# A change to a kernel

A Trainium2 kernel in Tile for eight cores. Each change is traced through the code before it is run; then its result is given, and at the end why.

## The inputs

From the reference program:

~~~python
D_MODEL = 1024
BATCH = 1
SEQ = 512
DEPTH = 1
CHUNK = 64
PLE_DIM = 256
HEAD_DIM = 64
SWA_HEADS = 8
SWA_KV_HEADS = 2
SWA_GROUP = SWA_HEADS // SWA_KV_HEADS
WINDOW = 128
SWA_BLOCK = WINDOW
FOX_HEADS = 8
FOX_BLOCK = 128
D_FF = 4 * D_MODEL
N_BRANCH = 2
RMS_EPS = 1e-6
SWA_Q = SWA_HEADS * HEAD_DIM
SWA_KV = SWA_KV_HEADS * HEAD_DIM
FOX_W = FOX_HEADS * HEAD_DIM
GATE_W = N_BRANCH * D_MODEL
SPLIT_POINTS = tuple(np.cumsum([SWA_Q, SWA_KV, SWA_KV, FOX_W, FOX_W, FOX_W, FOX_HEADS]).tolist())
D_IN = SPLIT_POINTS[-1] + GATE_W
kernel_name = "hybrid_swa_sink_fox_gated_block"
_drawn_inputs = setup_float32
def setup_float32(seed: int = 0) -> dict:
    key = jax.random.key(0)
    ks = jax.random.split(key, 18)
    def dense(k, fan_in, fan_out):
        return jax.random.normal(k, (DEPTH, fan_in, fan_out), jnp.float32) * fan_in ** -0.5
    def gain(k, shape):
        return 1.0 + 0.02 * jax.random.normal(k, shape, jnp.float32)
    return {
        "x": jax.random.normal(ks[0], (BATCH, SEQ, D_MODEL), jnp.float32),
        "p": jax.random.normal(ks[1], (DEPTH, BATCH, SEQ, PLE_DIM), jnp.float32),
        "g_mix": gain(ks[2], (DEPTH, D_MODEL)),
        "w_in": dense(ks[3], D_MODEL, D_IN),
        "b_forget": 3.0 + 0.5 * jax.random.normal(ks[4], (DEPTH, FOX_HEADS), jnp.float32),
        "swa_sinks": 0.5 * jax.random.normal(ks[5], (DEPTH, SWA_HEADS), jnp.float32),
        "w_br_swa": dense(ks[6], SWA_Q, D_MODEL),
        "w_br_fox": dense(ks[7], FOX_W, D_MODEL),
        "w_mix_out": dense(ks[8], D_MODEL, D_MODEL),
        "g_mlp": gain(ks[9], (DEPTH, D_MODEL)),
        "w_ff1": dense(ks[10], D_MODEL, D_FF),
        "w_ff2": dense(ks[11], D_FF, D_MODEL),
        "g_ple": gain(ks[12], (DEPTH, D_MODEL)),
        "w_ple_gate": dense(ks[13], D_MODEL, D_MODEL),
        "w_ple_proj": dense(ks[14], PLE_DIM, D_MODEL),
        "g_final": gain(ks[15], (D_MODEL,)),
    }
def setup_float32(seed=0):
    import zlib
    import numpy as np
    out = dict(_drawn_inputs(seed))
    spreads = {}
    factors = {'g_mix': 7.913,
     'swa_sinks': 8.0,
     'g_mlp': 9.432,
     'g_ple': 200.0,
     'g_final': 23.847,
     'p': 8.0,
     'w_ple_gate': 8.0,
     'w_ple_proj': 8.0}
    for name, (base, spread) in spreads.items():
        noise = np.random.default_rng([zlib.crc32(name.encode()), seed]).standard_normal(out[name].shape)
        drawn = base * np.exp(spread * noise) if base else spread * noise
        out[name] = __import__('jax').numpy.asarray(drawn.astype(out[name].dtype))
    for name, factor in factors.items():
        out[name] = (out[name] * factor).astype(out[name].dtype)
    return out
def setup_inputs():
    return {k: jnp.asarray(v).astype(jnp.bfloat16) for k, v in setup_float32(0).items()}
~~~

## The kernel

This version passes the check below.

~~~python
import concourse.bass as bass
from concourse import mybir
from concourse.libnrt import PhysicalAddress, get_dma_mask_from_physical, logical_to_physical_core_id
from concourse.masks import make_identity
BF = mybir.dt.bfloat16
F16 = mybir.dt.float16
F32 = mybir.dt.float32
AF = mybir.ActivationFunctionType
ALU = mybir.AluOpType
AX = mybir.AxisListType
ET = mybir.EngineType
ALL8 = ("core_a", "core_b", "hbm")
GROUPS = [list(range(8))]
EPS = 1e-6
NEG = -1e30
LNEXP = "natural_log_exp_and_others"
SIGM = "sigmoid_and_others"
def input_shard_spec():
    return {
        "p": (None, None, ALL8, None),
        "x": (None, ALL8, None),
        "b_forget": (None, ALL8),
        "swa_sinks": (None, ALL8),
        "w_ff1": (None, None, ALL8),
        "w_ff2": (None, ALL8, None),
    }
def kernel(tc, ins, outs):
    nc = tc.nc
    with (
        tc.sbuf_pool(name="sb", bufs=1) as sb,
        tc.sbuf_pool(name="wk", bufs=3) as wk,
        tc.psum_pool(name="ps", bufs=1) as pp,
        tc.manual_schedule(engines={ET.PE, ET.Activation, ET.DVE, ET.SP}),
    ):
        body(tc, nc, ins, outs[0], sb, wk, pp)
def body(tc, nc, ins, out, sb, wk, pp):
    V, S, G, T, D = nc.vector, nc.scalar, nc.gpsimd, nc.tensor, nc.sync
    def psA(name, dt=F32, shape=(128, 512)):
        return pp.tile(list(shape), dt, name=name, tag="A", bufs=4)
    def psB(name, dt=F32, shape=(128, 512)):
        return pp.tile(list(shape), dt, name=name, tag="B", bufs=2)
    def psC(name, dt=F32, shape=(128, 512)):
        return pp.tile(list(shape), dt, name=name, tag="C", bufs=2)
    def after(later, earlier):
        tc.add_manual_dep(later.ins, earlier.ins.name,
                          mybir.DependencyInfo(mybir.DependencyClass.Sync, mybir.DependencyReason.DATA),
                          reason="order of loads")
        return later
    S.preload_act_table_set(LNEXP)
    xo = sb.tile([64, 1024], BF, name="xo")
    S.dma_start(out=xo[:], in_=ins["x"][0])
    graw = sb.tile([8, 4, 128], BF, name="graw")
    gnames = ("g_mix", "g_mlp", "g_ple", "g_final")
    def load_g(i):
        src = ins[gnames[i]][:] if i == 3 else ins[gnames[i]][0]
        return (S if i == 0 else D).dma_start(out=graw[:, i, :], in_=src.rearrange("(k p) -> k p", p=128))
    load_g(0)
    bfo = sb.tile([128, 1], BF, name="bfo")
    S.dma_start(out=bfo[:], in_=ins["b_forget"][:, :].to_broadcast([128, 1]))
    w_in = ins["w_in"][0].rearrange("(k p) n -> p k n", p=128)
    wf8 = sb.tile([128, 8, 8], BF, name="wf8")
    S.dma_start(out=wf8[:], in_=w_in[:, :, 2304:2312])
    wbr = sb.tile([128, 8, 1024], BF, name="wbr", tag="big16")
    def load_br(h):
        D.dma_start(out=wbr[0:64, h:h + 2, :], in_=ins["w_br_swa"][0, h * 64:(h + 2) * 64].rearrange("(h d) n -> d h n", d=64))
        D.dma_start(out=wbr[64:128, h:h + 2, :], in_=ins["w_br_fox"][0, h * 64:(h + 2) * 64].rearrange("(h d) n -> d h n", d=64))
    pid = D.partition_id()
    QA, QB, KA, KB = (sb.tile([128, 512], F16, name=nm) for nm in ("QA", "QB", "KA", "KB"))
    sph = sb.tile([128, 4, 128], F16, name="sph")
    vz = sb.tile([128, 4, 3, 64], F16, name="vz")
    sinkc = sb.tile([128, 1], BF, name="sinkc")
    G.memset(sinkc[:], 0.0)
    wq = sb.tile([128, 8, 128], BF, name="wq")
    wkk = sb.tile([128, 8, 128], BF, name="wkk")
    wv = sb.tile([128, 8, 128], BF, name="wv")
    wf = sb.tile([128, 8, 1], BF, name="wf")
    wg = sb.tile([128, 8, 256], BF, name="wg")
    kv = (pid // 4) * 64
    D.dma_start(out=wq[:, :, 0:64], in_=w_in[:, :, bass.ds(pid * 64, 64)])
    D.dma_start(out=wq[:, :, 64:128], in_=w_in[:, :, bass.ds(pid * 64 + 768, 64)])
    D.dma_start(out=wkk[:, :, 0:64], in_=w_in[:, :, bass.ds(kv + 512, 64)])
    D.dma_start(out=wkk[:, :, 64:128], in_=w_in[:, :, bass.ds(pid * 64 + 1280, 64)])
    zero = sb.tile([128, 512], BF, name="zero")
    V.memset(zero[:], 0.0)
    slopes = sb.tile([128, 8], F32, name="slopes")
    for h in range(8):
        V.memset(slopes[:, h:h + 1], 2.0 ** (-(h + 1)))
    pid_s = S.partition_id()
    myslope = sb.tile([128, 1], F32, name="myslope")
    S.copy(myslope[:], slopes[:, bass.ds(pid_s, 1)])
    onesb = sb.tile([128, 128], BF, name="onesb")
    V.memset(onesb[:], 1.0)
    eps = sb.tile([128, 1], F32, name="eps")
    V.memset(eps[:], EPS)
    ramp = sb.tile([128, 32], BF, name="ramp")
    V.tensor_tensor_scan(ramp[:], onesb[:, 0:32], zero[:, 0:32], 0.0, op0=ALU.add, op1=ALU.add)
    rampT = sb.tile([128, 32], BF, name="rampT")
    V.transpose(rampT[:], ramp[:])
    idb = sb.tile([128, 128], BF, name="idb")
    V.memset(idb[:], 0.0)
    for i in range(4):
        r = slice(32 * i, 32 * i + 32)
        V.tensor_tensor(idb[r, r], ramp[r, :], rampT[r, :], op=ALU.is_equal)
    def warm(n, w=512):
        t = psB("warm")
        for _ in range(n):
            T.matmul(t[:, 0:w], zero[:, 0:128], zero[:, 0:w], start=True, stop=True)
    warm(4)
    xops = [psA("xops", BF, (128, 4, 64)) for _ in range(2)]
    for k in range(8):
        T.transpose(xops[k // 4][:, k % 4, :], xo[:, k * 128:(k + 1) * 128], idb[0:64, 0:64])
    gps = psC("gps", BF, (128, 4, 8))
    gT = sb.tile([128, 32], F32, name="gT")
    T.transpose(gps[:, 0, :], graw[:, 0, :], idb[0:8, 0:8])
    V.tensor_copy(gT[:, 0:8], gps[:, 0, :])
    def gB(i, k0, k1, w=64):
        return gT[:, 8 * i + k0:8 * i + k1].unsqueeze(2).to_broadcast([128, k1 - k0, w])
    def rstd_tail(sp, nm):
        ln = sb.tile([128, 64], F32, name="ln" + nm)
        S.activation(ln[:], sp[:], AF.Ln, bias=eps[:], scale=1.0 / 1024)
        r = sb.tile([128, 64], F32, name="r" + nm)
        S.activation(r[:], ln[:], AF.Exp, scale=-0.5)
        return r
    def stat_mm(sp, sq, k0, k1):
        for k in range(k0, k1):
            T.matmul(sp[:], onesb[:], sq[:, k, :], start=k == 0, stop=k == 7)
    H = ((0, 4), (4, 8))
    PIECES = ((0, 1), (1, 3), (3, 8))
    def norm_mul(nm, hg, r):
        u = []
        for i, (a, b) in enumerate(PIECES):
            t = sb.tile([128, b - a, 64], F16, name=f"{nm}{i}")
            last = V.tensor_tensor(t[:], hg[:, a:b, :], r[:].unsqueeze(1).to_broadcast([128, b - a, 64]), op=ALU.mult)
            u.append(t)
        return u, last
    def gather_u(u, nm, tag):
        res = []
        for i, (a, b) in enumerate(PIECES):
            t = sb.tile([128, b - a, 8, 64], F16, name=f"{nm}{i}", tag=f"{tag}{i}")
            with tc.collective(replica_groups=GROUPS, shared_outs=[t[:]], sems=1, stream=f"{nm}{i}") as cc:
                (recv,) = cc.sems
                inc = cc.remote_dma_broadcast_einops(t[:], u[i][:], remote_sem=recv, repeat="R p k f -> S p k R f")
                cc.wait_inc(recv, inc, acquire=[t[:]])
            res += [t[:, k] for k in range(b - a)]
        return res
    sq1 = sb.tile([128, 8, 64], BF, name="sq1")
    xg = sb.tile([128, 8, 64], F32, name="xg")
    ssp1 = psC("ssp1", F32, (128, 64))
    for i, (a, b) in enumerate(H):
        S.activation(sq1[:, a:b], xops[i][:], AF.Square)
        V.tensor_tensor(xg[:, a:b], xops[i][:], gB(0, a, b), op=ALU.mult)
        if i == 0:
            warm(1, 128)
        stat_mm(ssp1, sq1, a, b)
    r1 = rstd_tail(ssp1, "1")
    S.copy(wf[:], wf8[:, :, bass.ds(pid_s, 1)])
    u1, last_u1 = norm_mul("u1", xg, r1)
    warm(5)
    ua = gather_u(u1, "ua", "ug")
    def load_w(t, ap, k0, k1, dep=None):
        r = ap.rearrange("(k p) n -> p k n", p=128)
        i = D.dma_start(out=t[:, k0:k1, :], in_=r[:, k0:k1, :])
        if dep is not None:
            after(i, dep)
    after(D.dma_start(out=wv[:, :, 0:64], in_=w_in[:, :, bass.ds(kv + 640, 64)]), last_u1)
    D.dma_start(out=wv[:, :, 64:128], in_=w_in[:, :, bass.ds(pid * 64 + 1792, 64)])
    D.dma_start(out=sinkc[0:1, :], in_=ins["swa_sinks"][:, :])
    for i in range(2):
        D.dma_start(out=wg[:, i * 4:i * 4 + 4, :], in_=w_in[:, i * 4:i * 4 + 4, bass.ds(pid * 256 + 2312, 256)])
    for i in range(1, 4):
        load_g(i)
    po = sb.tile([64, 256], BF, name="po")
    D.dma_start(out=po[:], in_=ins["p"][0, 0])
    for h in range(0, 8, 2):
        load_br(h)
    wmix = sb.tile([128, 8, 1024], BF, name="wmix")
    for k in range(0, 6):
        load_w(wmix, ins["w_mix_out"][0], k, k + 1)
    tri = sb.tile([128, 512], F16, name="tri")
    G.memset(tri[:], 1.0)
    G.affine_select(out=tri[:], in_=tri[:], compare_op=ALU.is_ge, fill=0.0, base=0,
                    pattern=[[1, 512]], channel_multiplier=-1)
    cmask = sb.tile([128, 128], BF, name="cmask")
    G.memset(cmask[:], 0.0)
    G.affine_select(out=cmask[:], in_=cmask[:], compare_op=ALU.is_ge, fill=NEG, base=0,
                    pattern=[[-1, 128]], channel_multiplier=1)
    dist = sb.tile([128, 256], F32, name="dist")
    G.iota(dist[:], [[-1, 256]], base=128, channel_multiplier=1, allow_small_or_imprecise_dtypes=True)
    idh = sb.tile([128, 128], F16, name="idh")
    V.tensor_copy(idh[:], idb[:])
    dmask = sb.tile([128, 256], BF, name="dmask")
    V.scalar_tensor_tensor(dmask[:], dist[:], -1.0, dist[:], op0=ALU.mult, op1=ALU.min)
    V.memset(dmask[0:64, 192:256], NEG)
    V.memset(dmask[64:128, 0:64], NEG)
    dslope = sb.tile([128, 128], BF, name="dslope")
    V.tensor_scalar(dslope[:], idb[:], myslope[:], None, op0=ALU.mult)
    losel = sb.tile([64, 1], F32, name="losel")
    V.memset(losel[:], 0.0)
    V.memset(losel[0:2, :], -1.0)
    V.memset(losel[0:1, :], 0.0)
    V.memset(sph[:], 0.0)
    G.memset(QB[0:64, :], 0.0)
    G.memset(QB[0:3, :], 1.0)
    G.memset(QA[64:128, :], 0.0)
    G.memset(KA[64:128, :], 0.0)
    G.memset(vz[:, :, 1, :], 0.0)
    LAND = ((1, 2), (2, 4), (4, 6), (6, 8))
    land = [sb.tile([64, b - a, 1024], BF, name=f"land{a}") for a, b in LAND]
    for t in land:
        G.memset(t[:], 0.0)
    qp = psA("qp")
    kp = psA("kp")
    def qk_mm(w, p, k0, k1):
        for k in range(k0, k1):
            T.matmul(p[:], w[:, k, :], ua[k], start=k == 0, stop=k == 7)
    def f_mm():
        for t in range(4):
            for k in range(8):
                T.matmul(fps[:, t:t + 1], ua[k][:, 2 * t:2 * t + 2, :], wf[:, k, :], start=k == 0, stop=k == 7)
    vps = []
    def v_mm(i):
        p = psB("vps", F32, (128, 2, 128))
        for t in range(2):
            for k in range(8):
                T.matmul(p[:, t, :], ua[k][:, 4 * i + 2 * t:4 * i + 2 * t + 2, :], wv[:, k, :], start=k == 0, stop=k == 7)
        vps.append(p)
    def evac_half(eng, t, p, r, sc=1.0):
        r = slice(64 * r, 64 * r + 64)
        if eng is S:
            S.activation(t[r, :], p[r, :], AF.Copy, scale=sc)
        else:
            V.tensor_scalar(t[r, :], p[r, :], sc, None, op0=ALU.mult)
    fps = psC("fps", F32, (128, 4))
    lf, na, sp = (sb.tile([128, 4], F32, name=nm) for nm in ("lf", "na", "sp"))
    def sp_in():
        V.tensor_scalar(lf[:], fps[:], bfo[:], None, op0=ALU.add)
        V.scalar_tensor_tensor(na[:], lf[:], -1.0, lf[:], op0=ALU.mult, op1=ALU.min)
    def sp_act():
        S.activation(na[:], na[:], AF.Exp)
        S.activation(na[:], na[:], AF.Ln, bias=1.0)
    def sp_hi():
        V.scalar_tensor_tensor(sp[:], lf[:], 0.0, na[:], op0=ALU.min, op1=ALU.subtract)
        V.tensor_scalar(sph[:, :, 0:2], sp[:].unsqueeze(2).to_broadcast([128, 4, 2]), -1.0, None, op0=ALU.mult)
        V.scalar_tensor_tensor(sph[:, :, 2], sp[:], -1.0, sph[:, :, 0], op0=ALU.mult, op1=ALU.subtract)
    def v_out(eng, i):
        (S.copy if eng is S else V.tensor_copy)(vz[:, 2 * i:2 * i + 2, 0:3:2, :],
                                                vps[i][:].rearrange("p t (h d) -> p t h d", h=2))
    cps = psC("cps")
    chi = sb.tile([64, 512], F16, name="chi")
    def dec_mm():
        for t in range(4):
            T.matmul(cps[:, t * 128:512], sph[:, t, :], tri[:, 0:512 - t * 128], start=t == 0, stop=t == 3)
    def c_hi():
        S.copy(chi[:], cps[0:64, :])
    def c_lo():
        V.scalar_tensor_tensor(KB[0:64, :], chi[:], losel[:], cps[0:64, :], op0=ALU.mult, op1=ALU.add)
    oT = psC("oT")
    oS = sb.tile([128, 512], F16, name="oS")
    gsend = sb.tile([128, 2, 512], F16, name="gsend")
    class Unit:
        def __init__(self, half, n):
            self.half, self.n = half, n
            self.kb0 = (n - 1 if n else 0) if half == 0 else 0
            self.nk = n + 1 - self.kb0
            self.w = self.nk * 128
        def scores(self):
            qs = slice(self.n * 128, (self.n + 1) * 128)
            ks = slice(self.kb0 * 128, (self.n + 1) * 128)
            w = self.w
            s = self.s = psA("s")
            if self.half == 0:
                T.matmul(s[:, 0:w], QA[:, qs], KA[:, ks], start=True, stop=False)
                T.matmul(s[:, 0:w], dslope[:], dmask[:, 256 - w:256], start=False, stop=True)
                T.matmul(s[:, w:w + 1], onesb[:], sinkc[:], start=True, stop=True)
                self.we = w + 1
            else:
                T.matmul(s[:, 0:w], QB[:, qs], KB[:, ks], start=True, stop=False)
                T.matmul(s[:, w - 128:w], idb[:], cmask[:], start=False, stop=True)
                self.we = w
        def rmax(self):
            self.nm = wk.tile([128, 1], F32, name="nm", bufs=6)
            V.tensor_reduce(self.nm[:], self.s[:, 0:self.we], axis=AX.X, op=ALU.max, negate=True)
        def exp(self):
            self.P = wk.tile([128, 513], F16, name="P", bufs=6)
            self.rs = wk.tile([128, 1], F32, name="rs", bufs=6)
            S.activation(self.P[:, 0:self.we], self.s[:, 0:self.we], AF.Exp, bias=self.nm[:], accum_out=self.rs[:])
        def diag(self):
            rc = wk.tile([128, 1], F32, name="rc", bufs=6)
            V.reciprocal(rc[:], self.rs[:])
            self.dr = wk.tile([128, 128], F16, name="dr", bufs=6)
            V.tensor_scalar(self.dr[:], idh[:], rc[:], None, op0=ALU.mult)
        def trans(self):
            self.pt = psB("pt")
            for j in range(self.nk):
                T.matmul(self.pt[:, j * 128:(j + 1) * 128], self.P[:, j * 128:(j + 1) * 128], self.dr[:], start=True, stop=True)
        def evac(self, eng):
            self.PT = wk.tile([128, 512], F16, name="PT", bufs=8)
            (S.copy if eng is S else V.tensor_copy)(self.PT[:, 0:self.w], self.pt[:, 0:self.w])
        def pv(self):
            h, n = self.half, self.n
            for j in range(self.nk):
                T.matmul(oT[:, n * 128:(n + 1) * 128], vz[:, self.kb0 + j, h:h + 2, :],
                         self.PT[:, j * 128:(j + 1) * 128], start=False, stop=False, skip_group_check=True)
    gall = sb.tile([128, 2, 8, 64], F16, name="gall")
    def gate_act(b, gp):
        r = S.activation(gsend[:, b, :], gp[:], AF.Sigmoid)
        dst = gall[:, b]
        with tc.collective(replica_groups=GROUPS, shared_outs=[dst], sems=1, stream=f"g{b}") as cc:
            (recv,) = cc.sems
            inc = cc.remote_dma_broadcast_einops(dst, gsend[:, b, :], remote_sem=recv, rearrange="R p (S f) -> S p R f")
            cc.wait_inc(recv, inc, acquire=[dst])
        return r
    A = [Unit(0, n) for n in range(4)]
    B = [Unit(1, n) for n in range(4)]
    T.matmul(oT[:], zero[:, 0:128], zero[:], start=True, stop=False, skip_group_check=True)
    gp = [psC("gp0"), None]
    def gate_part(b, k0, k1):
        if gp[b] is None:
            gp[b] = psA("gp1")
        for k in range(k0, k1):
            T.matmul(gp[b][:], wg[:, k, b * 128:(b + 1) * 128], ua[k], start=k == 0, stop=k == 7)
    qk_mm(wkk, kp, 0, 1)
    qk_mm(wq, qp, 0, 1)
    qk_mm(wq, qp, 1, 3)
    qk_mm(wkk, kp, 1, 3)
    f_mm()
    qk_mm(wkk, kp, 3, 8)
    sp_in()
    sp_act()
    sp_hi()
    qk_mm(wq, qp, 3, 8)
    evac_half(S, KB, kp, 1)
    evac_half(V, KA, kp, 0)
    dec_mm()
    evac_half(S, QA, qp, 0, 0.125)
    evac_half(V, QB, qp, 1, 0.125)
    v_mm(0)
    c_hi()
    c_lo()
    A[3].scores()
    v_out(S, 0)
    A[1].scores()
    A[3].rmax()
    B[2].scores()
    A[1].rmax()
    B[1].scores()
    A[3].exp()
    v_mm(1)
    B[2].rmax()
    A[1].exp()
    B[1].rmax()
    B[2].exp()
    A[3].diag()
    B[3].scores()
    A[1].diag()
    B[1].exp()
    A[2].scores()
    B[2].diag()
    A[1].trans()
    v_out(S, 1)
    gate_part(1, 0, 2)
    B[3].rmax()
    B[2].trans()
    A[1].evac(V)
    A[0].scores()
    B[3].exp()
    gate_part(1, 2, 4)
    B[1].diag()
    A[2].rmax()
    B[2].evac(S)
    B[1].trans()
    B[0].scores()
    B[3].diag()
    A[1].pv()
    A[2].exp()
    gate_part(0, 0, 2)
    B[0].rmax()
    B[1].evac(V)
    B[0].exp()
    B[3].trans()
    A[2].diag()
    A[3].trans()
    A[0].rmax()
    gate_part(0, 2, 4)
    B[3].evac(S)
    A[3].evac(V)
    B[2].pv()
    B[0].diag()
    A[0].exp()
    A[2].trans()
    A[3].pv()
    B[0].trans()
    A[0].diag()
    gate_part(0, 4, 6)
    A[2].evac(S)
    B[0].evac(S)
    A[0].trans()
    A[2].pv()
    B[0].pv()
    B[3].pv()
    A[0].evac(S)
    B[1].pv()
    V.tensor_copy(oS[:, 128:512], oT[:, 128:512])
    gate_part(0, 6, 8)
    A[0].pv()
    S.preload_act_table_set(SIGM)
    last_o = V.tensor_copy(oS[:, 0:128], oT[:, 0:128])
    oall = sb.tile([128, 8, 64], F16, name="oall")
    with tc.collective(replica_groups=GROUPS, shared_outs=[oall[:]], sems=1, stream="o") as cc:
        (recv,) = cc.sems
        inc = cc.remote_dma_broadcast_einops(oall[:], oS[:], remote_sem=recv, rearrange="R p (S f) -> S p R f")
        cc.wait_inc(recv, inc, acquire=[oall[:]])
    last_g = gate_act(0, gp[0])
    gate_part(1, 4, 8)
    last_g = gate_act(1, gp[1])
    S.preload_act_table_set(LNEXP)
    for k in range(6, 8):
        load_w(wmix, ins["w_mix_out"][0], k, k + 1, last_g if k == 6 else None)
    mp = []
    def mp_init(i):
        a, b = H[i]
        p = psB("mp", F32, (128, 4, 64))
        T.matmul(p[:], zero[:, 0:128], zero[:, 0:256], start=True, stop=False, skip_group_check=True)
        for m in range(a, b):
            T.matmul(p[:, m - a, :], xo[:, m * 128:(m + 1) * 128], idb[0:64, 0:64], start=False, stop=False, skip_group_check=True)
        mp.append(p)
    mp_init(0)
    t1 = sb.tile([128, 8, 64], F16, name="t1")
    t2 = sb.tile([128, 8, 64], F16, name="t2")
    mixed = sb.tile([128, 8, 64], F16, name="mixed")
    for a, b in H:
        ya = psA("ya", F32, (128, 4, 64))
        yb = psA("yb", F32, (128, 4, 64))
        for m in range(a, b):
            ms = slice(m * 128, (m + 1) * 128)
            for h in range(8):
                T.matmul(ya[:, m - a, :], wbr[0:64, h, ms], oall[0:64, h, :], start=h == 0, stop=h == 7)
                T.matmul(yb[:, m - a, :], wbr[64:128, h, ms], oall[64:128, h, :], start=h == 0, stop=h == 7)
        def by_core(t):
            return t.rearrange("p (r b) f -> p r b f", b=2)
        gv = gall[:].rearrange("p b r f -> p r b f")
        V.tensor_tensor(by_core(t1[:, a:b]), by_core(ya[:]), gv[:, a // 2:b // 2], op=ALU.mult)
        V.tensor_tensor(by_core(t2[:, a:b]), by_core(yb[:]), gv[:, 4 + a // 2:4 + b // 2], op=ALU.mult)
        V.tensor_tensor(mixed[:, a:b], t1[:, a:b], t2[:, a:b], op=ALU.add)
    def proj64(p, w, src, k0, k1, m0=0, m1=8):
        for m in range(m0, m1):
            for k in range(k0, k1):
                T.matmul(p[:, m - m0, :], w[:, k, m * 128:(m + 1) * 128], src[:, k, :], start=k == k0, stop=k == k1 - 1)
    w1 = sb.tile([128, 8, 512], BF, name="w1")
    for k in range(0, 8, 2):
        load_w(w1, ins["w_ff1"][0], k, k + 2, last_g if k == 0 else None)
    wproj = sb.tile([128, 2, 1024], BF, name="wproj")
    load_w(wproj, ins["w_ple_proj"][0], 0, 2)
    mp_init(1)
    gps = psC("gps2", BF, (128, 3, 8))
    for i in range(3):
        T.transpose(gps[:, i, :], graw[:, 1 + i, :], idb[0:8, 0:8])
    V.tensor_copy(gT[:, 8:32], gps[:])
    pops = psC("pops", BF, (128, 2, 64))
    for k in range(2):
        T.transpose(pops[:, k, :], po[:, k * 128:(k + 1) * 128], idb[0:64, 0:64])
    poT = sb.tile([128, 2, 64], BF, name="poT")
    V.tensor_copy(poT[:], pops[:])
    def mix_mm(i, k0, k1):
        a, b = H[i]
        for m in range(a, b):
            for k in range(k0, k1):
                T.matmul(mp[i][:, m - a, :], wmix[:, k, m * 128:(m + 1) * 128], mixed[:, k, :], start=False, stop=False,
                         skip_group_check=True)
    h1 = sb.tile([128, 8, 64], F32, name="h1")
    hg1 = sb.tile([128, 8, 64], F32, name="hg1")
    sq2 = sb.tile([128, 8, 64], BF, name="sq2")
    ssp2 = psC("ssp2", F32, (128, 64))
    mix_mm(0, 0, 4)
    mix_mm(1, 0, 4)
    mix_mm(0, 4, 8)
    mix_mm(1, 4, 8)
    for i, (a, b) in enumerate(H):
        S.activation(sq2[:, a:b], mp[i][:], AF.Square)
        V.tensor_tensor(hg1[:, a:b], mp[i][:], gB(1, a, b), op=ALU.mult)
        stat_mm(ssp2, sq2, a, b)
    r2 = rstd_tail(ssp2, "2")
    u2, last_u2 = norm_mul("u2", hg1, r2)
    for i, (a, b) in enumerate(H):
        S.copy(h1[:, a:b], mp[i][:])
    ub = gather_u(u2, "ub", "ug")
    w2 = sb.tile([128, 4, 1024], BF, name="w2")
    for k in range(4):
        load_w(w2, ins["w_ff2"][0], k, k + 1, last_u2 if k == 0 else None)
    wple = sb.tile([128, 8, 1024], BF, name="wple", tag="big16")
    for k in range(8):
        load_w(wple, ins["w_ple_gate"][0], k, k + 1)
    pjp = psC("pjp", F32, (128, 8, 64))
    for m in range(8):
        for k in range(2):
            T.matmul(pjp[:, m, :], wproj[:, k, m * 128:(m + 1) * 128], poT[:, k, :], start=k == 0, stop=k == 1)
    pj = sb.tile([128, 8, 64], F32, name="pj")
    S.copy(pj[:], pjp[:])
    warm(2)
    aT = sb.tile([128, 4, 512], F16, name="aT")
    fp = [psA("fp") for _ in range(4)]
    for k0, k1 in ((0, 2), (2, 4)):
        for m in range(4):
            for k in range(k0, k1):
                T.matmul(fp[m][:], w1[:, k, m * 128:(m + 1) * 128], ub[k], start=k == 0, stop=False)
    for m in range(4):
        for k in range(4, 8):
            T.matmul(fp[m][:], w1[:, k, m * 128:(m + 1) * 128], ub[k], start=False, stop=k == 7)
        rl = wk.tile([128, 512], F16, name="rl")
        S.activation(rl[:], fp[m][:], AF.Relu, scale=1.0 / 16)
        V.tensor_tensor(aT[:, m, :], rl[:], rl[:], op=ALU.mult)
    CH = [(0, 2), (2, 4), (4, 6), (6, 7), (7, 8)]
    recvs = []
    h2 = sb.tile([128, 8, 64], F32, name="h2")
    hg2 = sb.tile([128, 8, 64], F32, name="hg2")
    sq3 = sb.tile([128, 8, 64], BF, name="sq3")
    ssp3 = psC("ssp3", F32, (128, 64))
    def ff2_mm(dp, m, k0, k1, t0=0, t1=512):
        for k in range(k0, k1):
            T.matmul(dp[:], w2[:, k, m * 128:(m + 1) * 128], aT[:, k, t0:t1], start=k == 0, stop=k == 3)
    def ff2_chunk(c):
        a, b = CH[c]
        n = b - a
        ds_ = wk.tile([128, n, 512], F16, name=f"ds{n}", bufs=3 if n == 2 else 2)
        if c == 4:
            for i, (f, t0) in enumerate(((V.tensor_copy, 0), (S.copy, 256))):
                dp = psA("dp", F32, (128, 256))
                ff2_mm(dp, a, 0, 4, t0, t0 + 256)
                f(ds_[:, 0, t0:t0 + 256], dp[:])
        elif c == 0:
            dps = [psA("dp") for _ in range(2)]
            for k0, k1 in ((0, 3), (3, 4)):
                for m in range(2):
                    ff2_mm(dps[m], m, k0, k1)
            V.tensor_copy(ds_[:, 0, :], dps[0][:])
            S.copy(ds_[:, 1, :], dps[1][:])
        else:
            for m in range(a, b):
                dp = psA("dp")
                ff2_mm(dp, m, 0, 4)
                if m % 2 or m == 6:
                    S.copy(ds_[:, m - a, :], dp[:])
                else:
                    V.tensor_copy(ds_[:, m - a, :], dp[:])
        dr_ = wk.tile([128, 8, n, 64], F16, name=f"drr{n}", bufs=3 if n == 2 else 2)
        with tc.collective(replica_groups=GROUPS, shared_outs=[dr_[:]], sems=1, stream=f"d{c}") as cc:
            (recv,) = cc.sems
            inc = cc.remote_dma_broadcast_einops(dr_[:], ds_[:], remote_sem=recv, rearrange="R p m (S f) -> S p R m f")
            cc.wait_inc(recv, inc, acquire=[dr_[:]])
        recvs.append(dr_)
    def sum_chunk(c):
        a, b = CH[c]
        sp2 = psB("sp2", F32, (128, b - a, 64))
        for r in range(8):
            T.matmul(sp2[:], idh[:], recvs[c][:, r, :, :], start=r == 0, stop=r == 7)
        V.scalar_tensor_tensor(h2[:, a:b, :], sp2[:], 256.0, h1[:, a:b, :], op0=ALU.mult, op1=ALU.add)
        S.activation(sq3[:, a:b], h2[:, a:b], AF.Square)
    for c in range(5):
        ff2_chunk(c)
    for c in range(4):
        sum_chunk(c)
    V.tensor_tensor(hg2[:, 0:4], h2[:, 0:4], gB(2, 0, 4), op=ALU.mult)
    sum_chunk(4)
    V.tensor_tensor(hg2[:, 4:8], h2[:, 4:8], gB(2, 4, 8), op=ALU.mult)
    stat_mm(ssp3, sq3, 0, 7)
    warm(1)
    stat_mm(ssp3, sq3, 7, 8)
    warm(4)
    r3 = rstd_tail(ssp3, "3")
    S.preload_act_table_set(SIGM)
    u3 = sb.tile([128, 8, 64], F16, name="u3")
    for a, b in H:
        V.tensor_tensor(u3[:, a:b], hg2[:, a:b], r3[:].unsqueeze(1).to_broadcast([128, 4, 64]), op=ALU.mult)
    th3 = sb.tile([128, 8, 64], F32, name="th3")
    ad = sb.tile([128, 8, 64], F32, name="ad")
    h3 = sb.tile([128, 8, 64], F32, name="h3")
    hg3 = sb.tile([128, 8, 64], BF, name="hg3")
    sq4 = sb.tile([128, 8, 64], BF, name="sq4")
    ssp4 = psC("ssp4", F32, (64, 1))
    PARTS = ((0, 3), (3, 6), (6, 8))
    lps = []
    for a, b in PARTS:
        lp = psA("lp", F32, (128, b - a, 64))
        proj64(lp, wple, u3, 0, 8, a, b)
        lps.append(lp)
    ops = [psB("op", BF, (64, 512)) for _ in range(2)]
    for i, (a, b) in enumerate(PARTS):
        S.activation(th3[:, a:b], lps[i][:], AF.Sigmoid)
        if i == 1:
            S.activation(sq4[:, 0:3], h3[:, 0:3], AF.Square)
        V.tensor_tensor(ad[:, a:b], th3[:, a:b], pj[:, a:b], op=ALU.mult)
        V.tensor_tensor(h3[:, a:b], ad[:, a:b], h2[:, a:b], op=ALU.add)
        if i == 1:
            G.tensor_tensor(sq4[:, a:b], h3[:, a:b], h3[:, a:b], op=ALU.mult)
        if i == 2:
            S.preload_act_table_set(LNEXP)
            V.tensor_tensor(sq4[:, a:b], h3[:, a:b], h3[:, a:b], op=ALU.mult)
        (V if i == 2 else G).tensor_tensor(hg3[:, a:b], h3[:, a:b], gB(3, a, b), op=ALU.mult)
    for k in range(8):
        T.matmul(ssp4[:], sq4[:, k, :], onesb[:, 0:1], start=k == 0, stop=k == 7)
        if k == 2:
            warm(1)
    for k in range(8):
        T.transpose(ops[k // 4][:, k % 4 * 128:k % 4 * 128 + 128], hg3[:, k, :], idb[:])
    r4 = sb.tile([64, 1], F32, name="r4")
    ln4 = sb.tile([64, 1], F32, name="ln4")
    S.activation(ln4[:], ssp4[:], AF.Ln, bias=eps[0:64], scale=1.0 / 1024)
    S.activation(r4[:], ln4[:], AF.Exp, scale=-0.5)
    ob = sb.tile([64, 1024], BF, name="ob")
    S.activation(ob[:, 0:512], ops[0][:], AF.Copy, scale=r4[:])
    V.tensor_scalar(ob[:, 512:1024], ops[1][:], r4[:], None, op0=ALU.mult)
    D.dma_start(out=out[0, 0:64], in_=ob[:])
    with tc.collective(replica_groups=GROUPS, shared_outs=[t[:] for t in land], sems=4, stream="z") as cc:
        for arm in tc.SwitchCoreId([ET.Pool], n=256):
            rank = arm.logical % 8
            def phys(r):
                return logical_to_physical_core_id(arm.logical - rank + r, arm.node_id_4)
            to = PhysicalAddress.from_phys(phys(0), node_id=arm.node_id_4)
            for i, (a, b) in enumerate(LAND):
                if a <= rank < b:
                    cc.remote_dma(land[i][:, rank - a, :], ob[:], remote_sem=cc.sems[i], pid=to.pnc, routing_id=to.rid,
                                  dma_engine_mask=get_dma_mask_from_physical(arm.pa.phys, to.phys))
            if rank == 0:
                cc.wait_entry_barrier(synchronizes=[t[:] for t in land])
                for i, (a, b) in enumerate(LAND):
                    n = sum(get_dma_mask_from_physical(phys(r), to.phys).bit_count() for r in range(a, b))
                    cc.wait_inc(cc.sems[i], n, acquire=[land[i][:]])
    for i, (a, b) in enumerate(LAND):
        (S if i % 2 else D).dma_start(out=out[0, a * 64:b * 64].rearrange("(r p) f -> p r f", p=64), in_=land[i][:])
~~~

## The check

Each version is built for the chip and then run in the instruction-level simulator with its race detector on. The run must end, and the outputs must be finite and agree with the reference within bounds. A version can fail by a data race, a semaphore race, a deadlock, NaN or inf, wrong values, a read of memory that it has not written, or a refusal by the build. The simulator fills memory that was never written with NaN and refuses most reads of bytes that still belong to an earlier tile. Tile gives a tile its slot at its first write; tiles of one tag take their slots in the order in which the code first writes them, while other ready work may be reordered; a deadlock over slots is found when the kernel is built.

## Change 1, to the kernel above

~~~diff
--- before.py
+++ after.py
@@ -49,6 +49,9 @@
     S.preload_act_table_set(LNEXP)
     xo = sb.tile([64, 1024], BF, name="xo")
     S.dma_start(out=xo[:], in_=ins["x"][0])
+    w_in = ins["w_in"][0].rearrange("(k p) n -> p k n", p=128)
+    wf8 = sb.tile([128, 8, 8], BF, name="wf8")
+    S.dma_start(out=wf8[:], in_=w_in[:, :, 2304:2312])
     graw = sb.tile([8, 4, 128], BF, name="graw")
     gnames = ("g_mix", "g_mlp", "g_ple", "g_final")
     def load_g(i):
@@ -57,9 +60,6 @@
     load_g(0)
     bfo = sb.tile([128, 1], BF, name="bfo")
     S.dma_start(out=bfo[:], in_=ins["b_forget"][:, :].to_broadcast([128, 1]))
-    w_in = ins["w_in"][0].rearrange("(k p) n -> p k n", p=128)
-    wf8 = sb.tile([128, 8, 8], BF, name="wf8")
-    S.dma_start(out=wf8[:], in_=w_in[:, :, 2304:2312])
     wbr = sb.tile([128, 8, 1024], BF, name="wbr", tag="big16")
     def load_br(h):
         D.dma_start(out=wbr[0:64, h:h + 2, :], in_=ins["w_br_swa"][0, h * 64:(h + 2) * 64].rearrange("(h d) n -> d h n", d=64))
@@ -449,8 +449,6 @@
     w1 = sb.tile([128, 8, 512], BF, name="w1")
     for k in range(0, 8, 2):
         load_w(w1, ins["w_ff1"][0], k, k + 2, last_g if k == 0 else None)
-    wproj = sb.tile([128, 2, 1024], BF, name="wproj")
-    load_w(wproj, ins["w_ple_proj"][0], 0, 2)
     mp_init(1)
     gps = psC("gps2", BF, (128, 3, 8))
     for i in range(3):
@@ -479,6 +477,7 @@
         S.activation(sq2[:, a:b], mp[i][:], AF.Square)
         V.tensor_tensor(hg1[:, a:b], mp[i][:], gB(1, a, b), op=ALU.mult)
         stat_mm(ssp2, sq2, a, b)
+        warm(10 if i else 1)
     r2 = rstd_tail(ssp2, "2")
     u2, last_u2 = norm_mul("u2", hg1, r2)
     for i, (a, b) in enumerate(H):
@@ -487,31 +486,26 @@
     w2 = sb.tile([128, 4, 1024], BF, name="w2")
     for k in range(4):
         load_w(w2, ins["w_ff2"][0], k, k + 1, last_u2 if k == 0 else None)
+    wproj = sb.tile([128, 2, 1024], BF, name="wproj")
+    load_w(wproj, ins["w_ple_proj"][0], 0, 2)
     wple = sb.tile([128, 8, 1024], BF, name="wple", tag="big16")
     for k in range(8):
         load_w(wple, ins["w_ple_gate"][0], k, k + 1)
-    pjp = psC("pjp", F32, (128, 8, 64))
-    for m in range(8):
-        for k in range(2):
-            T.matmul(pjp[:, m, :], wproj[:, k, m * 128:(m + 1) * 128], poT[:, k, :], start=k == 0, stop=k == 1)
-    pj = sb.tile([128, 8, 64], F32, name="pj")
-    S.copy(pj[:], pjp[:])
-    warm(2)
     aT = sb.tile([128, 4, 512], F16, name="aT")
     fp = [psA("fp") for _ in range(4)]
-    for k0, k1 in ((0, 2), (2, 4)):
+    for k0, k1 in PIECES[:-1]:
         for m in range(4):
             for k in range(k0, k1):
                 T.matmul(fp[m][:], w1[:, k, m * 128:(m + 1) * 128], ub[k], start=k == 0, stop=False)
     for m in range(4):
-        for k in range(4, 8):
+        for k in range(PIECES[-1][0], 8):
             T.matmul(fp[m][:], w1[:, k, m * 128:(m + 1) * 128], ub[k], start=False, stop=k == 7)
         rl = wk.tile([128, 512], F16, name="rl")
         S.activation(rl[:], fp[m][:], AF.Relu, scale=1.0 / 16)
         V.tensor_tensor(aT[:, m, :], rl[:], rl[:], op=ALU.mult)
     CH = [(0, 2), (2, 4), (4, 6), (6, 7), (7, 8)]
     recvs = []
-    h2 = sb.tile([128, 8, 64], F32, name="h2")
+    h2 = sb.tile([128, 8, 64], F16, name="h2")
     hg2 = sb.tile([128, 8, 64], F32, name="hg2")
     sq3 = sb.tile([128, 8, 64], BF, name="sq3")
     ssp3 = psC("ssp3", F32, (128, 64))
@@ -548,6 +542,19 @@
             inc = cc.remote_dma_broadcast_einops(dr_[:], ds_[:], remote_sem=recv, rearrange="R p m (S f) -> S p R m f")
             cc.wait_inc(recv, inc, acquire=[dr_[:]])
         recvs.append(dr_)
+    def sum_chunk_dve(c):
+        a, b = CH[c]
+        src = recvs[c]
+        n = 8
+        while n > 2:
+            n //= 2
+            t = wk.tile([128, n, b - a, 64], F16, name=f"tree{n}", bufs=1)
+            V.tensor_tensor(t[:], src[:, 0:n], src[:, n:2 * n], op=ALU.add)
+            src = t
+        s1 = wk.tile([128, b - a, 64], F32, name="tree1", bufs=1)
+        V.tensor_tensor(s1[:], src[:, 0], src[:, 1], op=ALU.add)
+        V.scalar_tensor_tensor(h2[:, a:b, :], s1[:], 256.0, h1[:, a:b, :], op0=ALU.mult, op1=ALU.add)
+        S.activation(sq3[:, a:b], h2[:, a:b], AF.Square)
     def sum_chunk(c):
         a, b = CH[c]
         sp2 = psB("sp2", F32, (128, b - a, 64))
@@ -557,7 +564,9 @@
         S.activation(sq3[:, a:b], h2[:, a:b], AF.Square)
     for c in range(5):
         ff2_chunk(c)
-    for c in range(4):
+        if c == 2:
+            sum_chunk_dve(0)
+    for c in range(1, 4):
         sum_chunk(c)
     V.tensor_tensor(hg2[:, 0:4], h2[:, 0:4], gB(2, 0, 4), op=ALU.mult)
     sum_chunk(4)
@@ -565,15 +574,21 @@
     stat_mm(ssp3, sq3, 0, 7)
     warm(1)
     stat_mm(ssp3, sq3, 7, 8)
-    warm(4)
+    pjp = psC("pjp", F32, (128, 8, 64))
+    for m in range(8):
+        for k in range(2):
+            T.matmul(pjp[:, m, :], wproj[:, k, m * 128:(m + 1) * 128], poT[:, k, :], start=k == 0, stop=k == 1)
+    pj = sb.tile([128, 8, 64], F16, name="pj")
+    warm(2)
     r3 = rstd_tail(ssp3, "3")
     S.preload_act_table_set(SIGM)
+    S.copy(pj[:], pjp[:])
     u3 = sb.tile([128, 8, 64], F16, name="u3")
     for a, b in H:
         V.tensor_tensor(u3[:, a:b], hg2[:, a:b], r3[:].unsqueeze(1).to_broadcast([128, 4, 64]), op=ALU.mult)
-    th3 = sb.tile([128, 8, 64], F32, name="th3")
-    ad = sb.tile([128, 8, 64], F32, name="ad")
-    h3 = sb.tile([128, 8, 64], F32, name="h3")
+    th3 = sb.tile([128, 8, 64], F16, name="th3")
+    ad = sb.tile([128, 8, 64], F16, name="ad")
+    h3 = sb.tile([128, 8, 64], F16, name="h3")
     hg3 = sb.tile([128, 8, 64], BF, name="hg3")
     sq4 = sb.tile([128, 8, 64], BF, name="sq4")
     ssp4 = psC("ssp4", F32, (64, 1))
~~~

### Trace

1. The hunks, in order.
   - `w_in`, `wf8` and the `wf8` DMA on the ACT queue move ahead of `graw` and `bfo`. SBUF only.
   - The `wproj` load (SP queue) moves from after `w1` to after the four `w2` loads.
   - `warm(10 if i else 1)` is added inside the loop that writes `sq2`, `hg1` and `ssp2`. Tag B of PSUM.
   - `pjp` (tag C), `pj` and a `warm(2)` move to after `stat_mm(ssp3, ...)`. `pj` becomes F16.
   - The `fp` loops take their k ranges from `PIECES`.
   - `h2`, `th3`, `ad`, `h3` become F16.
   - `sum_chunk_dve(0)` is added after `ff2_chunk(2)`, with new `wk` tiles `tree4`, `tree2`, `tree1`. The `sum_chunk` loop starts at 1.
   - `warm(4)` after `stat_mm(ssp3, sq3, 7, 8)` is removed.

2. Moved `wf8`. `w_in` is now defined earlier and is still in scope for `wq`, `wkk`, `wv` and `wg`. The first reader is `S.copy(wf[:], wf8[:, :, bass.ds(pid_s, 1)])`, far below. Shape and source are unchanged. Closed.

3. Moved `wproj`. Its only readers are the `pjp` matmuls, which now sit after `stat_mm(ssp3, sq3, 7, 8)`. The DMA is written before `ff2_chunk`, so the write precedes the read under the same name. On the SP queue it follows the `w2` loads, the first of which waits for `last_u2`. Whether `last_u2` can happen at all depends on the next step.

4. `warm` in the `ssp2` loop. `warm(n)` does `t = psB("warm")`, and `psB` is `tag="B", bufs=2`. Question: is a B slot free at that point?
   - `mp_init(i)` does `p = psB("mp", F32, (128, 4, 64))`, so `mp[0]` and `mp[1]` are two B tiles. Each is 4*64*4 = 1024 bytes, padded to one bank.
   - The first write of `mp[0]` is its `T.matmul(p[:], zero[:, 0:128], ...)`, and likewise for `mp[1]`. Both happen before the `mix_mm` calls.
   - Between them and the loop the tiles are `ya`, `yb` (A), `gps2`, `pops`, `ssp2` (C). No other B tile appears.
   - So at the loop both B slots belong to `mp[0]` and `mp[1]`.

5. When is `mp[0]` released? After `mp_init`, its accessors are the `mix_mm` matmuls, `S.activation(sq2[:, a:b], mp[i][:], AF.Square)`, the DVE multiply into `hg1`, and last `S.copy(h1[:, a:b], mp[i][:])`. That copy is written after `r2 = rstd_tail(ssp2, "2")` and `norm_mul`. The slot cannot be given away before that copy, because the copy still reads it.

6. The loop by hand.
   - i = 0: ACT does Square of `mp[0]`, DVE does `hg1[:, 0:4]`, PE does `stat_mm(ssp2, sq2, 0, 4)` (k = 0 starts, no stop). Then PE reaches `warm(1)`, a new B tile. It needs the slot of `mp[0]`, hence the copy `h1[:, 0:4]`.
   - i = 1: ACT does Square of `mp[1]`. PE's `stat_mm(ssp2, sq2, 4, 8)`, whose k = 7 has `stop`, stands behind the `warm(1)` matmul.
   - ACT next is Ln in `rstd_tail`, which reads `sp[:]` = `ssp2`, so it waits for that k = 7 matmul. The Exp and then the `h1` copies stand behind Ln on ACT.
   - The cycle: PE `warm(1)` → ACT `h1` copy of `mp[0]` → ACT Ln → PE `stat_mm` k = 4..7 → PE `warm(1)`.

7. Could an engine step round it? `tc.manual_schedule(engines={ET.PE, ET.Activation, ET.DVE, ET.SP})` names both PE and Activation, so the written order is what these two queues carry. The Trainium skill's PSUM page says the ScalarE queue is strict FIFO and that matmuls start and complete in program order; TensorE pulls ahead only weight loads. Neither engine can pass the blocked instruction.

8. Could there be a third B slot? The tags take 4 + 2 + 2 = 8 banks, all that the skill gives a partition. The earlier warms do not have this problem: `warm(1, 128)` in the `ssp1` loop runs while `xops` is in tag A, and the old `warm(2)` stood after the `h1` copies. The second new warm, `warm(10)`, would need the slot of `mp[1]` and has the same shape of wait: its copy too is behind the Ln, though with i = 1's `stat_mm` already issued that one alone would resolve. The `warm(1)` at i = 0 is the one that locks.

9. `pjp` in tag C. First-write order becomes `ssp2`, `ssp3`, `pjp`, `ssp4`. `pjp` needs the slot of `ssp2`, whose last reader is the Ln for `r2`, well before. `ssp4` needs that of `ssp3`, read by the Ln for `r3`, which waits only for matmuls already written ahead of it. No cycle here. The `warm(2)` there needs an `sp2` slot from `sum_chunk(3)`, whose DVE read waits on nothing later on PE. The evacuation `S.copy(pj[:], pjp[:])` precedes the first read of `pj` in `ad`. Closed.

10. The `fp` ranges. `PIECES[:-1]` gives k = 0, then 1..2, and `range(3, 8)` gives 3..7. Start is at k = 0 and stop at k = 7, with each k once. `ub` has 1 + 2 + 5 = 8 entries. Closed.

11. `sum_chunk_dve(0)`. `recvs[0]` is [128, 8, 2, 64]. n = 4: `tree4` = ranks 0..3 plus 4..7. n = 2: `tree2` = 0..1 plus 2..3. The loop ends, and `tree1` adds the last two in F32. All eight ranks are counted once, and every operand is SBUF on DVE. It sits after `ff2_chunk(2)`, and chunk 0's sends need no later work. `h2[:, 0:2]` is written here and the other chunks by `range(1, 4)` and `sum_chunk(4)`. Closed.

12. F16 ranges. `u2` is about 9 in size, so the squared-ReLU output through `w_ff2` gives `h2` near 100, with extremes of several hundred. `pj` is about 64. Both lie far below 65504. `hg2`, near 100 * 200, stays F32, and `u3` was F16 already. The rounding of 2^-11 in `h2` is of the same order as that of `u3`. No overflow follows.

13. Weighing. The wait in steps 4 to 8 holds on every schedule that keeps the written order of PE and ACT, and it comes before any of the numeric changes matters. The remaining edits close. The forecast is a deadlock over the two tag B slots: `warm(1)` needs the slot of `mp[0]` before the `ssp2` sum that leads to its release is finished. The build would be expected to find it.

Verdict before the run: it deadlocks (chance of passing: 4 in 100).

### Result

The version deadlocked.

~~~text
concourse.bass_interp.DeadlockException: Deadlock detected!
Tile warm_851 (needed by I-852, InstMatmult from kernel.py::107) is waiting for a slot of tag 'B' of pool 'ps' (bufs=2); all of that tag's slots are held by mp_609, mp_761.
If the tiles on a line above must be live at the same time, raise bufs= for their tag or give some of them another tag.
Core 0, ins I-855, InstMatmult from kernel.py::126 deadlocked waiting for instruction I-852, InstMatmult from kernel.py::107 to start in instruction I-855
Core 0, ins I-856, InstMatmult from kernel.py::126 deadlocked waiting for instruction I-855, InstMatmult from kernel.py::126 to start in instruction I-856
Core 0, ins I-857, InstMatmult from kernel.py::126 deadlocked waiting for instruction I-856, InstMatmult from kernel.py::126 to start in instruction I-857
Core 0, ins I-860, InstMatmult from kernel.py::107 deadlocked waiting for instruction I-852, InstMatmult from kernel.py::107 to start in instruction I-860
Core 0, ins I-860, InstMatmult from kernel.py::107 deadlocked waiting for instruction I-858, InstMatmult from kernel.py::126 to start in instruction I-860
Core 0, ins I-861, InstMatmult from kernel.py::107 deadlocked waiting for instruction I-860, InstMatmult from kernel.py::107 to start in instruction I-861
Core 0, ins I-862, InstMatmult from kernel.py::107 deadlocked waiting for instruction I-852, InstMatmult from kernels/tile_own_0
~~~

## Trying a fix

Steps 4 to 8 found this fault: warm_851, needed by I-852, is the i = 0 warm(1); mp_609 and mp_761 are mp[0] and mp[1]. Both loop warms move to tag A, whose ya and yb were read before mixed and therefore before mix_mm finishes.

~~~diff
--- before.py
+++ after.py
@@ -102,6 +102,6 @@
         r = slice(32 * i, 32 * i + 32)
         V.tensor_tensor(idb[r, r], ramp[r, :], rampT[r, :], op=ALU.is_equal)
-    def warm(n, w=512):
-        t = psB("warm")
+    def warm(n, w=512, ps=psB):
+        t = ps("warm")
         for _ in range(n):
             T.matmul(t[:, 0:w], zero[:, 0:128], zero[:, 0:w], start=True, stop=True)
@@ -478,5 +478,5 @@
         V.tensor_tensor(hg1[:, a:b], mp[i][:], gB(1, a, b), op=ALU.mult)
         stat_mm(ssp2, sq2, a, b)
-        warm(10 if i else 1)
+        warm(10 if i else 1, ps=psA)
     r2 = rstd_tail(ssp2, "2")
     u2, last_u2 = norm_mul("u2", hg1, r2)
~~~

The loop warms take tag A slots freed by DVE multiplies that precede mixed, so stat_mm no longer stands behind an h1 copy. The four fp tiles follow and wait at most for warm matmuls earlier on PE. No bank is added: 4 + 2 + 2 stays 8. The remaining risk is a fault hidden until now, chiefly the F16 rounding of h2 and the DVE tree; both look small against the bounds. Chance of passing: 88 in 100.

The patched version passed the check.

The passing run confirms that the loop warms no longer block, and that the rest of the change passes together with them; it was not run on a chip. No run tested the F16 tiles or `sum_chunk_dve` alone. The patch cures the fault and gives up nothing of the change. Tag C, with the slot of `pops` free by then, or `h1` copies moved ahead of each warm would also have served.

## Why change 1 failed

The deciding rule is that, when all slots of a tag are held, a new tile gets one only once some holder's last use is done, and that use must not depend on work queued behind the new tile's first write. The two slots come from `bufs=2` in `psB`, and the fixed order of PE and ScalarE from `tc.manual_schedule`. Before the change no tag B tile was first written between `mp_init(1)` and the `h1` copies.

On a chip. The build stops while the instructions are being ordered, so no program exists and nothing reaches a chip.

The trace in hindsight. Steps 4 to 8 decided it, and the message confirms the tile, the tag and the holders.

Two side remarks are false. Step 9 says the late `warm(2)` "needs an `sp2` slot from `sum_chunk(3)`"; the order in tag B is `sp2` of chunks 1, 2, 3, 4, then `warm(1)`, then `warm(2)`, so `warm(2)` takes chunk 4's slot or that of `warm(1)`. Its conclusion stands, since both are released by earlier work. Step 8 says `warm(10)` "would need the slot of `mp[1]`"; the slot of the finished `warm(1)` would serve too.

The patched version keeps the F16 tiles, the moved `pjp` and `sum_chunk_dve`, and it passed, so the conclusions of steps 9 to 12 hold together for the check.

To carry over. When a filler matmul that takes a new PSUM tile is added to an engine kept in written order, list the live holders of that tag and, if they take all its slots, check that some holder's last use can run without the filler or any matmul written after it.
